# A change to a kernel

A Trainium2 kernel in raw Bass. Each change is traced through the code before it is run; then its result is given, and at the end why.

## The inputs

From the reference program:

~~~python
D_MODEL = 1024
BATCH = 1
SEQ = 1024
DEPTH = 1
HEAD_DIM = 64
N_HEADS_A = 8
N_HEADS_B = 4
N_HEADS_MEM = 4
W_A = N_HEADS_A * HEAD_DIM
W_B = N_HEADS_B * HEAD_DIM
W_M = N_HEADS_MEM * HEAD_DIM
MIX_WIDTH = W_A + W_B + W_M
DILATED_PATTERNS = ((128, 1), (512, 4), (2048, 16))
N_IDX_HEADS = 8
IDX_DIM = 64
TOPK_MAX = 256
N_MEM = 256
Q_BLOCK = 128
RMS_EPS = 1e-6
SPLIT_SIZES = (W_A, W_A, W_A, W_B, HEAD_DIM, HEAD_DIM, W_M, MIX_WIDTH,
               N_IDX_HEADS * IDX_DIM, IDX_DIM, N_IDX_HEADS)
IN_COLS = W_A * 3 + W_B + 2 * HEAD_DIM + W_M + MIX_WIDTH + N_IDX_HEADS * IDX_DIM + IDX_DIM + N_IDX_HEADS
kernel_name = "hybrid_dilated_dsa_memory_block"
_drawn_inputs = setup_inputs
def setup_inputs(seed: int = 0) -> dict:
    key = jax.random.key(seed)
    ks = jax.random.split(key, 8)
    f32 = jnp.float32
    x = jax.random.normal(ks[0], (BATCH, SEQ, D_MODEL), f32)
    mem = jax.random.normal(ks[1], (BATCH, N_MEM, D_MODEL), f32)
    g_in = 1.0 + 0.01 * jax.random.normal(ks[2], (DEPTH, D_MODEL), f32)
    g_mem = 1.0 + 0.01 * jax.random.normal(ks[3], (DEPTH, D_MODEL), f32)
    w_in = jax.random.normal(ks[4], (DEPTH, D_MODEL, IN_COLS), f32) * (D_MODEL ** -0.5)
    w_mem_kv = jax.random.normal(ks[5], (DEPTH, D_MODEL, 2 * W_M), f32) * (D_MODEL ** -0.5)
    w_out = jax.random.normal(ks[6], (DEPTH, MIX_WIDTH, D_MODEL), f32) * (MIX_WIDTH ** -0.5)
    g_final = 1.0 + 0.01 * jax.random.normal(ks[7], (D_MODEL,), f32)
    return {"x": x, "mem": mem, "g_in": g_in, "g_mem": g_mem, "w_in": w_in,
            "w_mem_kv": w_mem_kv, "w_out": w_out, "g_final": g_final}
def setup_inputs(seed=0):
    import zlib
    import numpy as np
    out = dict(_drawn_inputs(seed))
    spreads = {}
    factors = {'g_in': 4.214, 'g_mem': 8.0, 'g_final': 5.722}
    for name, (base, spread) in spreads.items():
        noise = np.random.default_rng([zlib.crc32(name.encode()), seed]).standard_normal(out[name].shape)
        drawn = base * np.exp(spread * noise) if base else spread * noise
        out[name] = __import__('jax').numpy.asarray(drawn.astype(out[name].dtype))
    for name, factor in factors.items():
        out[name] = (out[name] * factor).astype(out[name].dtype)
    return out
~~~

## The kernel

This version passes the check below. Parts that the changes do not touch are left out, as marked.

~~~python
import math
from contextlib import ExitStack
import numpy as np
import concourse.bass as bass
from concourse import mybir
F32 = mybir.dt.float32
F32R = mybir.dt.float32r
ALU = mybir.AluOpType
ACT = mybir.ActivationFunctionType
AX_X = mybir.AxisListType.X
P = 128
T = 1024
D = 1024
KD = D // P
NT = T // P
N_MEM = 256
MT = N_MEM // P
DH = 64
HALF = 512
H_A, H_B, H_M, H_I = 8, 4, 4, 8
TOPK = 256
FIRST_TOPK = TOPK // P
# ... lines 23 to 33 left out
PAIRS = [("M", 0, 6), ("M", 1, 7), ("A", 0, 0), ("A", 1, 1), ("A", 2, 2), ("A", 3, 3), ("B", 0, 4), ("B", 1, 5)]
NP = len(PAIRS)
STEPS = NP * NT
GATES_WITH = {NP - 3: [NP - 3, NP - 1], NP - 1: []}
def w_tiles():
    def q_tile(p):
        g, j, _ = PAIRS[p]
        return "q", p, [({"A": C_QA, "B": C_QB, "M": C_QM}[g] + P * j, P)]
# ... lines 42 to 44 left out
    for p, (g, j, f) in enumerate(PAIRS):
        follows = PAIRS[p + 1][:2] if p + 1 < NP else None
        if follows and follows[0] == "A":
# ... lines 48 to 57 stand in the diff
W_OF = {(what, p): n for n, (what, p, _) in enumerate(W_TILES)}
# ... lines 59 to 64 stand in the diff
    return -(DH ** -0.5) / (slope_of(p, a) if PAIRS[p][0] == "B" else 1.0)
LAST_GATE_AT = [(NP - 3, 4), (NP - 3, 5)]
# ... lines 67 to 76 left out
CHUNK0 = [sum(len(chunks(q)) for q in range(s)) for s in range(STEPS + 1)]
def projection_of_step(s):
# ... lines 79 to 84 stand in the diff
        return W_OF["gate", NP - 1], LAST_GATE_AT.index((p, i))
# ... lines 86 to 98 stand in the diff
        return None
    w, b = projection_of_step(s - 1)
# ... lines 101 to 104 left out
IDX_TILES = list(range(FIRST_TOPK, NT))
# ... lines 106 to 132 left out
def build_program(nc, x, mem, g_in, g_mem, w_in, w_mem, w_out, g_final, dist_tab, a_tab, out):
    with ExitStack() as ctx:
        def sb(name, shape, dt=F32):
            return ctx.enter_context(nc.sbuf_tensor(name, shape, dt))
        def sem(name):
            return ctx.enter_context(nc.semaphore(name))
        h_hi = sb("h_hi", [P, KD, T], F32R)
        h_lo = sb("h_lo", [P, KD, T], F32R)
        w_hl = sb("w_hl", [P, 2, 2, KD, P], F32R)
        w_raw = sb("w_raw", [P, KD, P])
        qk = sb("qk", [P, 8, T], F32R)
        kk_b = sb("kk_b", [P, 2, T], F32R)
        v_sb = sb("v_sb", [P, 2, NT, P])
        vT = sb("vT", [P, HALF])
        gate = sb("gate", [P, T])
        v_b = sb("v_b", [P, NT, DH])
        w_i = sb("w_i", [P, NT, H_I])
        bias = sb("bias", [P, 2, T])
# ... lines 151 to 157 stand in the diff
        linv = sb("linv", [P, 4, 2, DH])
        nmax = sb("nmax", [P, 2, 2])
        picked = sb("picked", [P, T])
# ... lines 161 to 163 left out
        reach = sb("reach", [P, len(IDX_TILES)])
        failed = sb("failed", [P, 1], mybir.dt.int32)
        stat = sb("stat", [P, 5, MT + NT])
# ... lines 167 to 172 stand in the diff
                 bias[:, 0, :], bias[:, 1, :], prob[:, 1, 0, :], prob[:, 1, 1, :]]
        q_m = v_sb[:, 1, :, :].rearrange("p t f -> p (t f)")
        memT = v_sb[:, :, :, :].rearrange("p a b c -> p (a b c)").rearrange("p (k m) -> p k m", k=KD)
        wm_raw = probT[:, :, :, :, :].rearrange("p a b c d -> p (a b c d)").rearrange("p (a k m) -> p a k m", a=2, k=KD)
        relu = [prob[:, 0, 0, :], prob[:, 0, 1, :], prob[:, 1, 0, :], prob[:, 1, 1, :]]
        w_iT = [vT[0:H_I, :], v_b[0:H_I, :, :].rearrange("p t f -> p (t f)")]
        k_m = bias[:, 0, 0:2 * N_MEM].rearrange("p (a m) -> p a m", a=2)
# ... lines 180 to 191 stand in the diff
        idx_ps = [s_ps[0][:, :], s_ps[1][:, :], pt_both[:, :, :, :].rearrange("p a b c -> p (a b c)")]
        o_ps = ctx.enter_context(nc.psum_tensor("o_ps", [P, HALF], F32))
        j_ps = ctx.enter_context(nc.psum_tensor("j_ps", [P, HALF], F32))
# ... lines 195 to 232 left out
        mask_ready = sem("mask_ready")
        bias_in = sem("bias_in")
        scored = [sem("scored_a"), sem("scored_b")]
        biased = [sem("biased_a"), sem("biased_b")]
        prob_ready = [sem("prob_ready_a"), sem("prob_ready_b")]
        pt_done = [sem("pt_done_a"), sem("pt_done_b")]
        pt_ready = [sem("pt_ready_a"), sem("pt_ready_b")]
        pv_done = sem("pv_done")
# ... lines 241 to 243 left out
        og_ready = sem("og_ready")
        og_stored = [sem("og_stored0"), sem("og_stored1")]
        mixed_in = [sem("mixed_in0"), sem("mixed_in1")]
        wo_in = [sem(f"wo_in{n}") for n in range(WO_ROOMS)]
        wo_hi_ready = sem("wo_hi_ready")
        wo_lo_ready = [sem("wo_lo_ready0"), sem("wo_lo_ready1")]
        gf_in = sem("gf_in")
# ... lines 251 to 264 stand in the diff
        mem_t = mem.rearrange("b (t p) d -> (b t) p d", p=P)
        w_k = w_in.rearrange("l (k p) c -> (l p) k c", p=P)
# ... lines 267 to 269 left out
        def gates(p):
            return gate[:, :] if p < NP - 1 else v_sb[:, 0, :, :].rearrange("p t f -> p (t f)")
# ... lines 272 to 277 left out
        uses = [("w", w, b) for b in range(2) for w in range(2)] + [("wturn", 0, 0)]
# ... lines 279 to 287 left out
        for m, (kind, _, _) in enumerate(uses):
            if m < n_pre:
                bank_ids.append(2 if kind == "wturn" else sum(b < 2 for b in bank_ids) % 2)
            else:
                s = steps_of_uses[m - n_pre]
# ... lines 293 to 298 stand in the diff
            return what in ("kIwI", "qI", "k", "kvB") or (what == "q" and PAIRS[p][0] != "M")
        def splits(m):
# ... lines 301 to 303 left out
        def wait_evacuated(eng, m):
            eng.wait_ge(j_free, m + 1)
            if splits(m + 1):
                eng.wait_ge(j_split, splits(m + 1))
# ... lines 308 to 311 left out
        def _(sp):
# ... lines 313 to 338 left out
            sp.dma_start(dist[:, :], dist_tab).then_inc(consts_in, 16)
# ... lines 340 to 349 left out
            def store_mixed(p, g):
                cut = slice(HALF * g, HALF * g + HALF)
# ... lines 352 to 358 stand in the diff
                    sp.wait_ge(wo_hi_ready, n - WO_ROOMS + 1)
                    sp.wait_ge(wo_lo_ready[(n - WO_ROOMS) % 2], (n - WO_ROOMS) // 2 + 1)
# ... lines 361 to 373 stand in the diff
                if i == 0 and PAIRS[p][0] == "A":
                    for a in range(2):
                        sp.wait_ge(biased[a], s)
# ... lines 377 to 427 stand in the diff
        def _(pool):
            pool.memset(ident[:, :], 0.0).then_inc(ident_ready, 1)
# ... lines 430 to 432 left out
            def split_lo(w):
                pool.wait_ge(w_hi_ready, w + 1)
                n = width(w)
                pool.tensor_tensor(w_hl[:, w % 2, 1, :, 0:n], w_raw[:, :, 0:n],
                                   w_hl[:, w % 2, 0, :, 0:n].bitcast(F32), ALU.subtract).then_inc(w_lo_ready, 1)
# ... lines 438 to 441 left out
            def mask_diagonal(n):
                pool.wait_ge(reach_ready, n + 1)
                i = IDX_TILES[n]
# ... lines 445 to 450 stand in the diff
            split_lo(PRE_W + 1)
# ... lines 452 to 454 left out
            for s in range(STEPS):
                p, i = pair_of_step(s)
                if i == 0 and 1 <= p <= len(IDX_TILES):
# ... lines 458 to 463 left out
                    pool.tensor_scalar(x_slice(t), picked[:, n - 1::-1], -2e38, BIG,
                                       ALU.is_le, ALU.mult).then_inc(half_mask, 1)
                    masks += 1
                    pool.wait_ge(half_mask, masks)
                    pool.tensor_tensor(x_slice(t), x_slice(t), dist_slice(t), ALU.add).then_inc(mask_ready, 1)
# ... lines 469 to 473 left out
                for n in [n for n in wo_of_step(s) if n % 2 == 0]:
# ... lines 475 to 495 stand in the diff
            squares = [0]
            def square_sum(r):
# ... lines 498 to 501 left out
                act.activation(junk, x_raw[r], ACT.Square, accum_out=stat[:, 0, r:r + 1]).then_inc(squares_ready, 1)
            roots = [0]
            def root(a, b):
                act.wait_ge(var_ready, roots[0] + 1)
                roots[0] += 1
                act.activation(stat[:, 2, a:b], stat[:, 1, a:b], ACT.Sqrt).then_inc(root_ready, 1)
# ... lines 508 to 513 left out
            def evacuate(m):
# ... lines 515 to 526 left out
                else:
                    what, p, _ = W_TILES[w]
# ... lines 529 to 540 left out
                    elif what == "v":
                        last = act.activation(vT[:, :], bank[:, :], ACT.Copy)
# ... lines 543 to 553 stand in the diff
                        elif p >= 1:
                            act.wait_ge(og_stored[b], 16 * p)
                        last = act.activation(gates(p)[:, cut], bank[:, :], ACT.Copy)
                last.then_inc(j_free, 1)
                if m in key_uses:
                    act.wait_ge(j_free, m + 1)
                    act.activation(kk_b[DH:P, 0, cut], kk_b[0:DH, 0, cut].bitcast(F32), ACT.Copy).then_inc(k_copied, 1)
                if kind == "w" and W_TILES[w][0] == "gate" and b == 1:
                    act.wait_ge(j_free, m + 1)
                    act.activation(gates(W_TILES[w][1]), gates(W_TILES[w][1]), ACT.Silu).then_inc(gate_ready, 1)
            def high(v):
                half, k = v // KD, v % KD
                act.wait_ge(turned, v + 1)
                act.activation(h_hi[:, k, HALF * half:HALF * half + HALF], turn_banks[v % 6], ACT.Copy,
                               scale=g_cols[:, k:k + 1]).then_inc(hi_ready, 1)
# ... lines 569 to 617 left out
            evacuate(m + 2)
# ... lines 619 to 633 stand in the diff
                act.wait_ge(pt_done[0], g + 1)
                if g >= 2:
                    act.wait_ge(pv_done, g - 1)
                n = len(chunks(s)[c])
                act.activation(probT[:, g % 2, 0, 0:n, :], pt_ps[0][:, 0:n, :], ACT.Copy).then_inc(pt_ready[0], 1)
            def keep_values(p, b):
# ... lines 640 to 642 left out
                act.activation(dst, pt_ps[0][:, :, 0:n], ACT.Copy).then_inc(v_kept, 1)
            def exponent(s, a):
# ... lines 645 to 647 left out
                act.activation(prob[:, a, s % 2, 0:n], prob[:, a, s % 2, 0:n], ACT.Exp, scale=-1.0,
                               bias=nmax[:, a, s % 2:s % 2 + 1],
                               accum_out=lsum[:, p % 2, i, a:a + 1]).then_inc(prob_ready[a], 1)
            for s in range(STEPS + 1):
# ... lines 652 to 658 left out
                if s < STEPS:
# ... lines 660 to 667 left out
                    for n in wo_of_step(s):
# ... lines 669 to 701 stand in the diff
            def link(ins):
# ... lines 703 to 705 left out
            def variance(a, b, ready):
                dve.tensor_scalar(stat[:, 1, a:b], stat[:, 0, a:b], 1.0 / D, EPS, ALU.mult, ALU.add).then_inc(ready, 1)
# ... lines 708 to 714 left out
            def low(v):
                half, k = v // KD, v % KD
                dve.wait_ge(hi_ready, v + 1)
                at = (slice(None), k, slice(HALF * half, HALF * half + HALF))
# ... lines 719 to 750 left out
            def split_low(m):
                _, w, b = uses[m]
                bank = bank_of(m)
                what, p, _ = W_TILES[w]
                cut = slice(HALF * b, HALF * b + HALF)
                dve.wait_ge(j_free, m + 1)
                def part(dst, rows, hi, scale=1.0):
                    return dve.scalar_tensor_tensor(out=dst, in0=bank[rows, :], scalar=scale, in1=hi.bitcast(F32),
                                                    op0=ALU.mult, op1=ALU.subtract)
                lower, upper, both = slice(0, DH), slice(DH, P), slice(0, P)
# ... lines 761 to 766 left out
                elif what == "qI":
                    part(q_i[upper, 2 * p, cut], lower, q_i[lower, 2 * p, cut], DH ** -0.5)
                    last = part(q_i[lower, 2 * p + 1, cut], upper, q_i[upper, 2 * p + 1, cut], DH ** -0.5)
# ... lines 770 to 777 stand in the diff
                low(v)
# ... lines 779 to 892 left out
            def invert_sums(p, g):
# ... lines 894 to 897 left out
                dve.tensor_copy(linv[:, :, :, :], inverse.unsqueeze(3).broadcast_to([P, 4, 2, DH])).then_inc(linv_ready, 1)
                groups[0] += 1
            def finish_group(p, g):
                dve.wait_ge(gate_ready, sum(w <= W_OF["gate", p] for (what, _), w in W_OF.items() if what == "gate"))
                dve.wait_ge(linv_turned, groups[0])
                cut = slice(HALF * g, HALF * g + HALF)
                dve.tensor_tensor(gates(p)[:, cut], pt_ps[0][:, :, :].rearrange("p a b -> p (a b)"),
                                  gates(p)[:, cut], ALU.mult).then_inc(linv_used, 1)
# ... lines 906 to 920 stand in the diff
                if s >= 1:
# ... lines 922 to 926 left out
                if s < STEPS:
                    if i == 0 and 1 <= p <= len(IDX_TILES):
                        settle(IDX_TILES[p - 1])
# ... lines 930 to 944 stand in the diff
                    dve.wait_ge(wo_hi_ready, n + 1)
                    dve.tensor_tensor(wo_lo[:, n, :], wo_raw[n % WO_ROOMS],
# ... lines 947 to 966 stand in the diff
            def turn(v):
# ... lines 968 to 975 left out
            def turn_mem(n):
# ... lines 977 to 979 left out
                for a in range(2):
                    for t in range(MT):
                        at = N_MEM * a + P * t
# ... lines 983 to 1042 left out
            def product(banks, q_hi, q_lo, k_hi, k_lo, i):
                tile = slice(P * i, P * i + P)
                last = [None, None]
                for c in range(0, P * (i + 1), HALF):
                    keys = slice(c, min(c + HALF, P * (i + 1)))
                    for n, (q, k) in enumerate([(q_hi, k_hi), (q_lo, k_hi), (q_hi, k_lo)]):
                        for a in range(2):
                            rows = slice(DH * a, DH * a + DH)
                            last[a] = pe.matmul(banks[a][:, keys], q[rows, tile], k[rows, keys],
                                                start=(n == 0), stop=(n == 2))
                return last
# ... lines 1054 to 1080 left out
            def scores(s):
                p, i = pair_of_step(s)
                g = PAIRS[p][0]
                if i % 4 == 0:
                    wait_evacuated(pe, use_number["w", W_OF["q", p], i // 4])
                    if ("kvB", p) in W_OF:
                        pe.wait_ge(k_copied, key_uses.index(use_number["w", W_OF["kvB", p], i // 4]) + 1)
# ... lines 1088 to 1093 stand in the diff
                else:
                    for a in range(2):
                        pe.wait_ge(biased[a], s)
                if g == "M":
                    last = []
                    for a in range(2):
                        rows = slice(DH * a, DH * a + DH)
                        last += [pe.matmul(s_ps[a][:, 0:N_MEM], q_m[rows, P * i:P * i + P], k_m[rows, PAIRS[p][1], :],
                                           start=True, stop=True)]
                elif g == "A":
# ... lines 1104 to 1110 stand in the diff
                g = CHUNK0[s] + c
                for a in range(2):
# ... lines 1113 to 1121 left out
                    last.then_inc(pt_done[a], 1)
            def values(s, c):
                p, i = pair_of_step(s)
                g = CHUNK0[s] + c
                pr, j = PAIRS[p][0], PAIRS[p][1]
                for a in range(2):
                    pe.wait_ge(pt_ready[a], g + 1)
                if i % 4 == 0 and c == 0 and (p, i // 4) in V_TURNS:
                    pe.wait_ge(v_kept, v_turns_before(p, i // 4) + 1)
                if i % 4 == 0 and c == 0 and s >= 4:
                    pe.wait_ge(og_ready, s // 4)
                at = slice(P * (i % 4), P * (i % 4) + P)
                nk = key_tiles(s)
                for n, k in enumerate(chunks(s)[c]):
                    for a in range(2):
                        if pr == "A":
                            v = v_sb[:, p % 2, k, DH * a:DH * a + DH]
                        elif pr == "B":
                            v = v_b[:, k, :]
                        else:
                            v = v_m[:, k, P * j + DH * a:P * j + DH * a + DH]
                        last = pe.matmul(o_ps[DH * a:DH * a + DH, at], v, probT[:, g % 2, a, n, :],
                                         start=(k == 0), stop=(k == nk - 1))
                last.then_inc(pv_done, 1)
            def turn_values(s):
                p, b = v_turn_of_step(s)
                pe.wait_ge(j_free, use_number["w", *projection_of_step(s - 1)] + 1)
                pe.wait_ge(pt_ready[0], CHUNK0[s])
# ... lines 1150 to 1155 left out
            def turn_sums(s):
                p, i = pair_of_step(s)
                pe.wait_ge(linv_ready, s // 4 + 1)
                pe.wait_ge(pt_ready[0], CHUNK0[s + 1])
# ... lines 1160 to 1191 stand in the diff
                    turn_prob(s - 1, 0)
                two = s >= 1 and len(chunks(s - 1)) == 2
# ... lines 1194 to 1211 left out
                if s >= 1 and (s - 1) % 4 == 3:
                    turn_sums(s - 1)
# ... lines 1214 to 1222 stand in the diff
def window_tables():
    d, _ = distance_table()
# ... lines 1225 to 1249 left out
~~~

## The check

Each version is built for the chip and then run in the instruction-level simulator with its race detector on. The run must end, and the outputs must be finite and agree with the reference within bounds. A version can fail by a data race, a semaphore race, a deadlock, NaN or inf, wrong values, a read of memory that it has not written, or a refusal by the build. The simulator fills memory that was never written with NaN and refuses most reads of bytes that still belong to an earlier tile. The race detector takes semaphore waits and drains, with what follows from them, as order. Queue order serves between TensorE's matmuls and transposes, except in the row-tile case below; on another engine it does not order a compute instruction's write after an earlier compute instruction's read, whatever the distance. It also counts as data races, when nothing orders them, two engines on one PSUM bank and 32-partition quadrant, reads included; two matmuls from different row tiles of one tiling mode into one bank and quadrant; and two Pool instructions in which different Q7 cores both read or both write the same 16 partitions, the cores being counted from each operand's start partition. A wait on an engine's compute instruction covers its earlier compute instructions. Most reads of SBUF or PSUM bytes last written under another tensor's name are refused, padding included.

## Change 1, to the kernel above

~~~diff
--- before.py
+++ after.py
@@ -48,10 +48,12 @@
             out += [("k", p + 1, [(C_KA + P * follows[1], P)])]
         if follows == ("B", 0):
             out += [("kvB", p + 1, [(C_KB, DH), (C_VB, DH)])]
+        if p == NP - 2:
+            out += [q_tile(p + 1)]
         out += [("gate", q, [(C_GATE + P * PAIRS[q][2], P)]) for q in GATES_WITH.get(p, [p])]
         if follows and follows[0] == "A":
             out += [("v", p + 1, [(C_VA + P * follows[1], P)])]
-        if follows:
+        if follows and p < NP - 2:
             out += [q_tile(p + 1)]
     return out
 W_TILES = w_tiles()
@@ -59,6 +61,7 @@
 N_W = len(W_TILES)
 PRE_W = W_OF["q", 0] + 1
 SLOT = {"k": 0, "kvB": 0, "gate": 2, "v": 4, "q": 6}
+Q_SLOT = [0] * (NP - 1) + [2]
 def slope_of(p, a):
     return 2.0 ** (-8.0 * (2 * PAIRS[p][1] + a + 1) / H_B)
 def query_scale(p, a):
@@ -79,6 +82,8 @@
     p, i = pair_of_step(s)
     for what, at in SLOT.items():
         w = W_OF.get((what, p if what == "gate" else p + 1))
+        if (what, p) == ("q", NP - 2):
+            at = 0
         if w is not None and w >= PRE_W and i in (at, at + 1) and (what, p) != ("gate", NP - 1):
             return w, i - at
     if (p, i) in LAST_GATE_AT:
@@ -86,13 +91,35 @@
     return None
 def coming(s):
     return min([projection_of_step(q)[0] for q in range(s, STEPS) if projection_of_step(q)], default=N_W)
-WO_PER_STEP = [3, 2, 2, 1]
+WO_PER_STEP = [2, 2, 2, 2]
+WO_FIRST = STEPS - NT - len(WO_PER_STEP)
 WO_ROOMS = 3
-EARLY = NT // 2
-EARLY_OUT = {STEPS - 3: (None, (0, 0), None), STEPS - 2: ((0, 1), (1, 0), None),
-             STEPS - 1: ((1, 1), (2, 0), None), STEPS: ((2, 1), (3, 0), (3, 1))}
+OUT_TILES = [4, 5, 6, 7, 0, 1, 2, 3]
+OUT_UNITS = [(t, b) for t in OUT_TILES for b in range(2)]
+LATE = [4, 5, 6, 7]
+FILL_OUT = {STEPS - 8: (None, None, (4, 0)),
+            STEPS - 7: ((4, 1), None, (5, 0)),
+            STEPS - 6: ((5, 1), None, (6, 0)),
+            STEPS - 5: ((6, 1), None, (7, 0)),
+            STEPS - 4: ((7, 1), None, (0, 0)),
+            STEPS - 3: ((0, 1), (1, 0), None),
+            STEPS - 2: ((1, 1), (2, 0), None),
+            STEPS - 1: ((2, 1), None, None),
+            STEPS: ((3, 0), None, (3, 1))}
+LENT_OUT = [(4, 0), (5, 0), (6, 0)]
+MIX_AT = {STEPS - NT - 3: [0], STEPS - NT - 2: [1], STEPS - 7: [2], STEPS - 6: [3],
+          STEPS - 5: [4], STEPS - 4: [5], STEPS - 3: [6], STEPS - 2: [7]}
+PART_AT = {STEPS - NT - 3: (NP - 2, 0), STEPS - NT: (NP - 2, 1), STEPS - 4: (NP - 1, 0), STEPS: (NP - 1, 1)}
+PARTS = list(PART_AT.values())
+PART_SLOT = {NP - 2: 6, NP - 1: 4}
+def unit_number(t, b):
+    return OUT_UNITS.index((t, b))
+def unit_before(t, b):
+    u, lent = unit_number(t, b), (t, b) in LENT_OUT
+    same = [unit_number(*q) for q in OUT_UNITS[:u] if (q in LENT_OUT) == lent]
+    return same[-1] + 1 if same else 0
 def wo_of_step(s):
-    at = s - (STEPS - NT)
+    at = s - WO_FIRST
     return range(sum(WO_PER_STEP[:at]), sum(WO_PER_STEP[:at + 1])) if 0 <= at < len(WO_PER_STEP) else range(0)
 def v_turn_of_step(s):
     if s == 0 or projection_of_step(s - 1) is None:
@@ -151,7 +178,7 @@
         prob = sb("prob", [P, 2, 2, T])
         probT = sb("probT", [P, 2, 2, 4, P])
         idx = sb("idx", [P, X_COLS])
-        mixed_dram = nc.dram_tensor("mixed_scratch", (NP - 1, P, T), F32, kind="Internal").ap()
+        mixed_dram = nc.dram_tensor("mixed_scratch", (NP - 2, P, T), F32, kind="Internal").ap()
         dist = sb("dist", [P, T])
         ident = sb("ident", [P, P])
         lsum = sb("lsum", [P, 2, NT, 2])
@@ -167,6 +194,7 @@
         g_rows = sb("g_rows", [2 * KD, P])
         g_cols = sb("g_cols", [P, 2 * KD])
         rungs = sb("rungs", [P, 2, HALVINGS + 1])
+        gf_row = sb("gf_row", [P, D])
         q_i = qk[:, :, :]
         kk_i = kk_b[:, :, :]
         x_raw = [idx[:, 0:T], idx[:, T:2 * T], idx[:, 2 * T:3 * T], idx[:, 3 * T:4 * T], picked[:, :], dist[:, :],
@@ -180,12 +208,11 @@
         v_m = picked[:, T - 2 * N_MEM:T].rearrange("p (t f) -> p t f", t=MT)
         vmT = vT[:, 0:2 * N_MEM].rearrange("p (a m) -> p a m", a=2)
         wo_hi, wo_lo = h_hi, h_lo
-        wo_raw = [bias[:, 0, :], bias[:, 1, :], w_raw[:, :, :].rearrange("p k m -> p (k m)")]
-        y_rows = [gate[:, :], v_sb[:, 1, :, :].rearrange("p t f -> p (t f)"), dist[:, :], picked[:, :],
-                  prob[:, 0, 0, :], prob[:, 1, 0, :], prob[:, 0, 1, :], prob[:, 1, 1, :]]
-        gf_row = idx[:, 0:T]
-        sq_junk = qk[:, 2, :]
-        mixed = [bias[:, b, 0:(NP - 1) * P].rearrange("p (q t) -> p q t", q=NP - 1) for b in range(2)]
+        wo_raw = [v_sb[:, 1, :, :].rearrange("p t f -> p (t f)"), picked[:, :],
+                  w_raw[:, :, :].rearrange("p k m -> p (k m)")]
+        y_rows = [gate[:, :], idx[:, 0:T], idx[:, T:2 * T], idx[:, 2 * T:3 * T], *wo_raw, dist[:, :]]
+        sq_junk = qk[:, 0, :]
+        mixed = [bias[:, b, 0:(NP - 2) * P].rearrange("p (q t) -> p q t", q=NP - 2) for b in range(2)]
         s_ps = [ctx.enter_context(nc.psum_tensor(f"s_ps{a}", [P, T], F32)) for a in range(2)]
         pt_both = ctx.enter_context(nc.psum_tensor("pt_ps", [P, 2, 4, P], F32))
         pt_ps = [pt_both[:, a, :, :] for a in range(2)]
@@ -251,14 +278,18 @@
         xr_in = [sem(f"xr_in{t}") for t in range(NT)]
         mix_hi_ready = sem("mix_hi_ready")
         mix_lo_ready = sem("mix_lo_ready")
-        last_hi_ready = sem("last_hi_ready")
-        last_lo_ready = sem("last_lo_ready")
+        part_hi_ready = sem("part_hi_ready")
+        part_lo_ready = sem("part_lo_ready")
+        last_added = sem("last_added")
+        y_scaled = sem("y_scaled")
+        y_inverse = sem("y_inverse")
         out_done = sem("out_done")
         y_added = sem("y_added")
         ysq_ready = sem("ysq_ready")
         yvar_ready = sem("yvar_ready")
         yroot_ready = sem("yroot_ready")
         y_final = sem("y_final")
+        y_final_pool = sem("y_final_pool")
         stored = sem("stored")
         dve_seq = sem("dve_seq")
         x_t = x.rearrange("b (t p) d -> (b t) p d", p=P)
@@ -293,6 +324,8 @@
                 bank_ids.append(3 if key_tiles(s) <= 4 and s % 2 == 0 else 0)
         def bank_of(m):
             return [j_ps[:, :], o_ps[:, :], turn_banks[4], s_ps[0][:, HALF:T]][bank_ids[m]]
+        def out_bank(t, b):
+            return s_ps[0][:, HALF:T] if (t, b) in LENT_OUT else j_ps[:, :]
         def is_split(m):
             kind, w, _ = uses[m]
             what, p, _ = W_TILES[w] if kind == "w" else (None, None, None)
@@ -352,7 +385,11 @@
                 sp.wait_ge(og_ready, 2 * p + g + 1)
                 sp.dma_start(mixed_dram[p][:, cut], gates(p)[:, cut]).then_inc(og_stored[g], 16)
             def load_wo(n):
-                if n == WO_ROOMS - 1:
+                if n == 0:
+                    sp.wait_ge(pv_done, CHUNK0[STEPS - 2 * NT])
+                if n == 1:
+                    sp.wait_ge(mask_ready, len(IDX_TILES))
+                if n == 2:
                     sp.wait_ge(w_hi_ready, N_W)
                     sp.wait_ge(w_lo_ready, N_W)
                 if n >= WO_ROOMS:
@@ -361,13 +398,17 @@
                 sp.dma_start(wo_raw[n % WO_ROOMS], wo_k[PAIRS[n][2]]).then_inc(wo_in[n % WO_ROOMS], 16)
             def load_residual(t):
                 sp.dma_start(y_rows[t], x_t[t]).then_inc(xr_in[t], 16)
-            def load_mixed(t):
-                sp.wait_ge(og_stored[t // EARLY], 16 * (NP - 1))
-                if t >= 2:
-                    sp.wait_ge(mix_hi_ready, t - 1)
-                    sp.wait_ge(mix_lo_ready, t - 1)
-                sp.dma_start(mixed[t % 2], mixed_dram[:, :, P * t:P * t + P].rearrange("q p t -> p q t")) \
-                    .then_inc(mixed_in[t % 2], 16)
+            def load_mixed(n):
+                t = OUT_TILES[n]
+                if n < 2:
+                    for a in range(2):
+                        sp.wait_ge(biased[a], STEPS - 2 * NT)
+                sp.wait_ge(og_stored[t // 4], 16 * (NP - 2))
+                if n >= 2:
+                    sp.wait_ge(mix_hi_ready, n - 1)
+                    sp.wait_ge(mix_lo_ready, n - 1)
+                sp.dma_start(mixed[n % 2], mixed_dram[:, :, P * t:P * t + P].rearrange("q p t -> p q t")) \
+                    .then_inc(mixed_in[n % 2], 16)
             load_ahead(PRE_W + 3)
             for s in range(STEPS):
                 p, i = pair_of_step(s)
@@ -377,51 +418,46 @@
                         if PAIRS[p - 1][0] == "M":
                             sp.wait_ge(biased[1 - a], s)
                         sp.dma_start(bias[:, a, :], a_tab[2 * PAIRS[p][1] + a]).then_inc(bias_in, 16)
-                if s == (NP - 1) * NT:
-                    load_wo(2)
-                if s >= 1 and i % 4 == 0 and s <= (NP - 1) * NT:
+                if s >= 1 and i % 4 == 0 and s <= (NP - 2) * NT:
                     store_mixed((s - 1) // NT, (s - 1) % NT // 4)
                 load_ahead(coming(s) + 3)
-                last = s - (STEPS - NT)
-                if last == -NT:
+                at = s - (STEPS - 2 * NT)
+                if at == 1:
                     load_wo(0)
                     load_wo(1)
-                if last >= 0:
-                    for n in wo_of_step(s):
-                        if WO_ROOMS <= n + WO_ROOMS - 1 < NP:
-                            load_wo(n + WO_ROOMS - 1)
-                if last == 4:
+                if at == 2:
+                    load_wo(2)
+                    load_mixed(0)
+                    load_mixed(1)
+                for n in wo_of_step(s):
+                    if n + WO_ROOMS < NP:
+                        load_wo(n + WO_ROOMS)
+                if at == NT - 1:
+                    sp.dma_start(gf_row[:, :], g_final.unsqueeze(0).broadcast_to([P, D])).then_inc(gf_in, 16)
                     for b in range(2):
                         sp.wait_ge(wo_lo_ready[b], NP // 2)
-                        load_mixed(b)
-                    for g in range(2):
-                        sp.wait_ge(og_stored[g], 16 * (NP - 1))
+                    for t in LATE[:WO_ROOMS]:
+                        load_residual(t)
+                if at == NT + 1:
+                    load_mixed(2)
+                    for a in range(2):
+                        sp.wait_ge(biased[a], STEPS - NT + FIRST_TOPK)
+                    load_residual(7)
+                    sp.wait_ge(part_lo_ready, 2)
                     load_residual(0)
-                    sp.wait_ge(pv_done, CHUNK0[STEPS - 2 * NT])
-                    load_residual(1)
+                    load_mixed(3)
+                if NT + 2 <= at < NT + 6:
+                    load_mixed(at - NT + 2)
+                if at >= NT + 5:
                     for a in range(2):
                         sp.wait_ge(biased[a], s)
-                    load_residual(2)
-                    sp.wait_ge(mask_ready, len(IDX_TILES))
-                    load_residual(3)
-                if last == 5:
-                    for a in range(2):
-                        sp.wait_ge(biased[a], s)
-                    sp.dma_start(gf_row, g_final.unsqueeze(0).broadcast_to([P, D])).then_inc(gf_in, 16)
-                if last == 6:
-                    load_mixed(2)
+                    load_residual(at - NT - 4)
             assert next_w == N_W
-            for parity in range(2):
-                for a in range(2):
-                    sp.wait_ge(pt_done[a], CHUNK0[STEPS - 1 + parity])
-                    load_residual(EARLY + 2 * parity + a)
-                load_mixed(3 + parity)
-            load_mixed(5)
-            load_mixed(6)
-            for t in range(NT):
-                if t == EARLY:
-                    load_mixed(7)
-                sp.wait_ge(y_final, t + 1)
+            for t in (0, 1, 4, 2, 5, 3, 6, 7):
+                if t in LATE:
+                    sp.wait_ge(y_final, LATE.index(t) + 1)
+                else:
+                    sp.wait_ge(y_final_pool, t + 1)
                 sp.dma_start(out_t[t], y_rows[t]).then_inc(stored, 16)
             sp.wait_ge(stored, 16 * NT)
         @block.gpsimd
@@ -445,6 +481,16 @@
                 diagonal = x_slice(i)[:, P * i:P * (i + 1)]
                 pool.affine_select(out=diagonal, in_=diagonal, compare_op=ALU.is_ge, fill=-BIG, base=0,
                                    pattern=[[-1, P]], channel_multiplier=1).then_inc(idx_masked, 1)
+            def mix_lo(n):
+                pool.wait_ge(mix_hi_ready, n + 1)
+                pool.tensor_tensor(w_hl[:, n % 2, 1, 0:NP - 2, :], mixed[n % 2],
+                                   w_hl[:, n % 2, 0, 0:NP - 2, :].bitcast(F32), ALU.subtract).then_inc(mix_lo_ready, 1)
+            def part_lo(s):
+                p, g = PART_AT[s]
+                tokens = slice(HALF * g, HALF * g + HALF)
+                pool.wait_ge(part_hi_ready, PARTS.index((p, g)) + 1)
+                pool.tensor_tensor(qk[:, PART_SLOT[p] + 1, tokens], gates(p)[:, tokens],
+                                   qk[:, PART_SLOT[p], tokens].bitcast(F32), ALU.subtract).then_inc(part_lo_ready, 1)
             for w in range(PRE_W + 1):
                 split_lo(w)
             mask_diagonal(0)
@@ -475,21 +521,14 @@
                     pool.wait_ge(wo_hi_ready, n + 1)
                     pool.tensor_tensor(wo_lo[:, n, :], wo_raw[n % WO_ROOMS],
                                        wo_hi[:, n, :].bitcast(F32), ALU.subtract).then_inc(wo_lo_ready[0], 1)
-            def mix_lo(t):
-                pool.wait_ge(mix_hi_ready, t + 1)
-                pool.tensor_tensor(w_hl[:, t % 2, 1, 0:NP - 1, :], mixed[t % 2],
-                                   w_hl[:, t % 2, 0, 0:NP - 1, :].bitcast(F32), ALU.subtract).then_inc(mix_lo_ready, 1)
-            def last_lo(t):
-                pool.wait_ge(last_hi_ready, t + 1)
-                pool.tensor_tensor(w_hl[:, t % 2, 1, NP - 1, :], gates(NP - 1)[:, P * t:P * t + P],
-                                   w_hl[:, t % 2, 0, NP - 1, :].bitcast(F32), ALU.subtract).then_inc(last_lo_ready, 1)
-            mix_lo(0)
-            mix_lo(1)
-            last_lo(0)
-            last_lo(1)
-            for t in range(2, NT):
-                mix_lo(t)
-                last_lo(t)
+                for n in MIX_AT.get(s, []):
+                    mix_lo(n)
+                if s in PART_AT:
+                    part_lo(s)
+            pool.wait_ge(gf_in, 16)
+            for t in range(4):
+                pool.wait_ge(y_scaled, t + 1)
+                pool.tensor_tensor(y_rows[t], y_rows[t], gf_row[:, :], ALU.mult).then_inc(y_final_pool, 1)
         @block.scalar
         def _(act):
             junk = prob[:, 0, 0, :]
@@ -543,11 +582,12 @@
                     elif what == "q" and PAIRS[p][0] == "M":
                         last = act.activation(q_m[:, cut], bank[:, :], ACT.Copy, scale=query_scale(p, 0))
                     elif what == "q" and PAIRS[p][0] == "A":
-                        last = act.activation(qk[:, 0, cut], bank[:, :], ACT.Copy, scale=query_scale(p, 0))
+                        last = act.activation(qk[:, Q_SLOT[p], cut], bank[:, :], ACT.Copy, scale=query_scale(p, 0))
                     elif what == "q":
                         for a in range(2):
                             rows = slice(DH * a, DH * a + DH)
-                            last = act.activation(qk[rows, 0, cut], bank[rows, :], ACT.Copy, scale=query_scale(p, a))
+                            last = act.activation(qk[rows, Q_SLOT[p], cut], bank[rows, :], ACT.Copy,
+                                                  scale=query_scale(p, a))
                     else:
                         if p == NP - 1:
                             act.wait_ge(pv_done, CHUNK0[(NP - 3) * NT])
@@ -619,15 +659,27 @@
             split_hi(PRE_W + 1)
             m += 3
             assert m == n_pre
-            def mix_hi(t):
-                act.wait_ge(mixed_in[t % 2], 16 * (t // 2 + 1))
-                if t >= 2:
-                    act.wait_ge(out_done, 2 * (t - 1))
-                act.activation(w_hl[:, t % 2, 0, 0:NP - 1, :], mixed[t % 2], ACT.Copy).then_inc(mix_hi_ready, 1)
-            def last_hi(t):
-                act.wait_ge(og_ready, 2 * (NP - 1) + t // EARLY + 1)
-                act.activation(w_hl[:, t % 2, 0, NP - 1, :], gates(NP - 1)[:, P * t:P * t + P],
-                               ACT.Copy).then_inc(last_hi_ready, 1)
+            def mix_hi(n):
+                act.wait_ge(mixed_in[n % 2], 16 * (n // 2 + 1))
+                if n >= 2:
+                    act.wait_ge(out_done, 2 * (n - 1))
+                act.activation(w_hl[:, n % 2, 0, 0:NP - 2, :], mixed[n % 2], ACT.Copy).then_inc(mix_hi_ready, 1)
+            def part_hi(s):
+                p, g = PART_AT[s]
+                tokens = slice(HALF * g, HALF * g + HALF)
+                act.wait_ge(og_ready, 2 * p + g + 1)
+                act.activation(qk[:, PART_SLOT[p], tokens], gates(p)[:, tokens], ACT.Copy).then_inc(part_hi_ready, 1)
+            def square_row(t):
+                if t in LATE:
+                    act.wait_ge(last_added, LATE.index(t) + 1)
+                else:
+                    act.wait_ge(y_added, unit_number(t, 1) + 1)
+                if t >= 1:
+                    act.wait_ge(ysq_ready, t)
+                act.activation(sq_junk, y_rows[t], ACT.Square, accum_out=stat[:, 0, t:t + 1]).then_inc(ysq_ready, 1)
+            def y_root(n, a, b):
+                act.wait_ge(yvar_ready, n + 1)
+                act.activation(stat[:, 2, a:b], stat[:, 1, a:b], ACT.Sqrt).then_inc(yroot_ready, 1)
             next_w = PRE_W + 2
             def copy_probT(s, c):
                 g = CHUNK0[s] + c
@@ -669,33 +721,33 @@
                         act.wait_ge(wo_in[n % WO_ROOMS], 16 * (n // WO_ROOMS + 1))
                         act.wait_ge(j_done, projected(N_W - 1))
                         act.activation(wo_hi[:, n, :], wo_raw[n % WO_ROOMS], ACT.Copy).then_inc(wo_hi_ready, 1)
-                if s == STEPS - 4:
+                if s in MIX_AT and s < STEPS - NT:
                     act.wait_ge(j_done, projected(N_W - 1))
-                    mix_hi(0)
-                    mix_hi(1)
-                if s == STEPS - 3:
-                    last_hi(0)
-                    last_hi(1)
-                if s in (STEPS - 2, STEPS - 1):
-                    mix_hi(s - STEPS + 4)
-                    last_hi(s - STEPS + 4)
+                for n in MIX_AT.get(s, []):
+                    mix_hi(n)
+                if s in PART_AT:
+                    part_hi(s)
+                if STEPS - 2 <= s < STEPS:
+                    square_row(s - STEPS + 2)
             assert m == len(uses)
-            def square_row(t):
-                act.wait_ge(y_added, 2 * t + 2)
-                if t >= 1:
-                    act.wait_ge(ysq_ready, t)
-                act.activation(sq_junk, y_rows[t], ACT.Square, accum_out=stat[:, 0, t:t + 1]).then_inc(ysq_ready, 1)
-            def y_root(n, a, b):
-                act.wait_ge(yvar_ready, n + 1)
-                act.activation(stat[:, 2, a:b], stat[:, 1, a:b], ACT.Sqrt).then_inc(yroot_ready, 1)
-            for t in range(NT):
-                if t + 4 < EARLY + 2 or t >= EARLY and t + 2 < NT:
-                    ahead = t + 4 if t < EARLY else t + 2
-                    mix_hi(ahead)
-                    last_hi(ahead)
-                square_row(t)
-                if t >= EARLY - 1:
-                    y_root(t - EARLY + 1, 0 if t < EARLY else t, t + 1)
+            square_row(2)
+            square_row(3)
+            y_root(0, 0, 4)
+            def scale_row(t):
+                act.activation(y_rows[t], y_rows[t], ACT.Copy, scale=stat[:, 3, t:t + 1]).then_inc(y_scaled, 1)
+            act.wait_ge(y_inverse, 1)
+            scale_row(0)
+            scale_row(1)
+            square_row(4)
+            y_root(1, 4, 5)
+            scale_row(2)
+            square_row(5)
+            y_root(2, 5, 6)
+            scale_row(3)
+            square_row(6)
+            y_root(3, 6, 7)
+            square_row(7)
+            y_root(4, 7, 8)
         @block.vector
         def _(dve):
             chain = [0]
@@ -770,8 +822,9 @@
                 elif PAIRS[p][0] == "A":
                     last = part(qk[both, 1, cut], both, qk[both, 0, cut], query_scale(p, 0))
                 else:
-                    part(qk[lower, 1, cut], lower, qk[lower, 0, cut], query_scale(p, 0))
-                    last = part(qk[upper, 1, cut], upper, qk[upper, 0, cut], query_scale(p, 1))
+                    hi, lo = qk[:, Q_SLOT[p], cut], qk[:, Q_SLOT[p] + 1, cut]
+                    part(lo[lower, :], lower, hi[lower, :], query_scale(p, 0))
+                    last = part(lo[upper, :], upper, hi[upper, :], query_scale(p, 1))
                 last.then_inc(j_split, 1)
             split_low(0)
             for v in range(KD, 2 * KD):
@@ -906,15 +959,19 @@
                 dve.wait_ge(linv_used, groups[0])
                 dve.wait_ge(pv_done, CHUNK0[p * NT + 4 * g + 4])
                 dve.tensor_tensor(gates(p)[:, cut], o_ps[:, :], gates(p)[:, cut], ALU.mult).then_inc(og_ready, 1)
-            def add_residual(t, b):
-                bank = j_ps[:, :] if t < EARLY else s_ps[t % 2][:, HALF * b:HALF * b + HALF]
+            def add_out(t, b):
                 row = y_rows[t][:, HALF * b:HALF * b + HALF]
-                dve.wait_ge(out_done, 2 * t + b + 1)
+                dve.wait_ge(out_done, unit_number(t, b) + 1)
                 dve.wait_ge(xr_in[t], 16)
-                dve.tensor_tensor(row, bank, row, ALU.add).then_inc(y_added, 1)
+                dve.tensor_tensor(row, out_bank(t, b), row, ALU.add).then_inc(y_added, 1)
+            def add_last(n):
+                row = y_rows[LATE[n]]
+                dve.wait_ge(out_done, len(OUT_UNITS) + n + 1)
+                dve.wait_ge(y_added, unit_number(LATE[n], 1) + 1)
+                dve.tensor_tensor(row, s_ps[n % 2][:, :], row, ALU.add).then_inc(last_added, 1)
             for s in range(STEPS + 1):
                 p, i = pair_of_step(s)
-                early = EARLY_OUT.get(s, (None, None, None))
+                early = FILL_OUT.get(s, (None, None, None))
                 if s < STEPS:
                     add_bias(s, 0)
                     add_bias(s, 1)
@@ -930,15 +987,15 @@
                     if i >= 1 and p < len(IDX_TILES):
                         choose_slots(p, CHOICE_SLOTS[2 * i - 2])
                 if early[0]:
-                    add_residual(*early[0])
+                    add_out(*early[0])
                 if s >= 1 and len(chunks(s - 1)) == 2:
                     copy_probT(s - 1, 1)
                 if early[1]:
-                    add_residual(*early[1])
+                    add_out(*early[1])
                 if s >= 1 and (s - 1) % 4 == 3:
                     finish_group(pair_of_step(s - 1)[0], (s - 1) % NT // 4)
                 if early[2]:
-                    add_residual(*early[2])
+                    add_out(*early[2])
                 if s < STEPS and projection_of_step(s) and is_split(use_number["w", *projection_of_step(s)]):
                     split_low(use_number["w", *projection_of_step(s)])
                 for n in [n for n in wo_of_step(s) if n % 2 == 1]:
@@ -947,20 +1004,26 @@
                                       wo_hi[:, n, :].bitcast(F32), ALU.subtract).then_inc(wo_lo_ready[1], 1)
                 if s < STEPS and i >= 1 and p < len(IDX_TILES):
                     choose_slots(p, CHOICE_SLOTS[2 * i - 1])
-            def final_norm(n, a, b):
+            def start_norm(n, a, b):
                 dve.wait_ge(ysq_ready, b)
                 variance(a, b, yvar_ready)
                 dve.wait_ge(yroot_ready, n + 1)
                 inverse_root(a, b)
-                for t in range(a, b):
-                    dve.scalar_tensor_tensor(out=y_rows[t], in0=y_rows[t], scalar=stat[:, 3, t:t + 1], in1=gf_row,
-                                             op0=ALU.mult, op1=ALU.mult).then_inc(y_final, 1)
+            def final_norm(t):
+                dve.scalar_tensor_tensor(out=y_rows[t], in0=y_rows[t], scalar=stat[:, 3, t:t + 1], in1=gf_row[:, :],
+                                         op0=ALU.mult, op1=ALU.mult).then_inc(y_final, 1)
+            add_last(0)
+            start_norm(0, 0, 4)
+            dve.drain().then_inc(y_inverse, 1)
+            add_last(1)
+            add_last(2)
             dve.wait_ge(gf_in, 16)
-            final_norm(0, 0, EARLY)
-            for t in range(EARLY, NT):
-                add_residual(t, 0)
-                add_residual(t, 1)
-                final_norm(t - EARLY + 1, t, t + 1)
+            start_norm(1, 4, 5)
+            final_norm(4)
+            add_last(3)
+            for n in range(1, 4):
+                start_norm(n + 1, LATE[n], LATE[n] + 1)
+                final_norm(LATE[n])
         @block.tensor
         def _(pe):
             pe.wait_ge(ident_ready, 2)
@@ -1088,6 +1151,8 @@
                 if s >= 1 and key_tiles(s) > 4 >= key_tiles(s - 1):
                     lent = [m for m, b in enumerate(bank_ids) if b == 3 and steps_of_uses[m - n_pre] < s]
                     wait_evacuated(pe, lent[-1])
+                    if p == NP - 1:
+                        pe.wait_ge(y_added, unit_number(*LENT_OUT[-1]) + 1)
                 if s == 0:
                     pe.wait_ge(j_free, n_pre)
                     pe.wait_ge(relu_ready, len(IDX_UNITS))
@@ -1104,7 +1169,8 @@
                     slot = K_SLOT[p % 2]
                     last = product(s_ps, qk[:, 0, :], qk[:, 1, :], qk[:, slot, :], qk[:, slot + 1, :], i)
                 else:
-                    last = product(s_ps, qk[:, 0, :], qk[:, 1, :], kk_b[:, 0, :], kk_b[:, 1, :], i)
+                    q = Q_SLOT[p]
+                    last = product(s_ps, qk[:, q, :], qk[:, q + 1, :], kk_b[:, 0, :], kk_b[:, 1, :], i)
                 for a in range(2):
                     last[a].then_inc(scored[a], 1)
             def turn_prob(s, c):
@@ -1160,32 +1226,52 @@
                 for c in range(4):
                     last = pe.transpose(pt_ps[0][:, c, :], linv[:, c, :, :].rearrange("p a f -> p (a f)"), ident[:, :])
                 last.then_inc(linv_turned, 1)
+            def parts_of(p, t, b):
+                at = slice(P * t, P * t + P)
+                hi, lo = qk[:, PART_SLOT[p], at], qk[:, PART_SLOT[p] + 1, at]
+                halves = slice(HALF * b, HALF * b + HALF)
+                return [(hi, wo_hi[:, p, halves]), (hi, wo_lo[:, p, halves]), (lo, wo_hi[:, p, halves])]
             def project_out(t, b):
-                if (t, b) == (0, 0):
-                    wait_evacuated(pe, len(uses) - 1)
+                n = OUT_TILES.index(t)
+                cut = slice(HALF * b, HALF * b + HALF)
+                bank = out_bank(t, b)
+                if n == 0 and b == 0:
                     pe.wait_ge(wo_hi_ready, NP)
                     for half in range(2):
                         pe.wait_ge(wo_lo_ready[half], NP // 2)
-                elif t < EARLY:
-                    pe.wait_ge(y_added, 2 * t + b)
-                elif t < EARLY + 2:
-                    pe.wait_ge(biased[t % 2], STEPS)
+                    for a in range(2):
+                        pe.wait_ge(biased[a], STEPS - NT)
+                if unit_before(t, b):
+                    pe.wait_ge(y_added, unit_before(t, b))
                 else:
-                    pe.wait_ge(y_added, 2 * (t - 2) + b + 1)
+                    wait_evacuated(pe, len(uses) - 1)
                 if b == 0:
-                    pe.wait_ge(mix_lo_ready, t + 1)
-                    pe.wait_ge(last_lo_ready, t + 1)
-                hi, lo = w_hl[:, t % 2, 0], w_hl[:, t % 2, 1]
+                    pe.wait_ge(mix_lo_ready, n + 1)
+                hi, lo = w_hl[:, n % 2, 0], w_hl[:, n % 2, 1]
                 passes = [(hi, wo_hi), (hi, wo_lo), (lo, wo_hi)]
-                cut = slice(HALF * b, HALF * b + HALF)
-                bank = j_ps[:, :] if t < EARLY else s_ps[t % 2][:, cut]
-                for p in range(NP):
+                for p in range(NP - 2):
                     for q, (a, c) in enumerate(passes):
-                        last = pe.matmul(bank, a[:, p, :], c[:, p, cut],
-                                         start=(p == 0 and q == 0), stop=(p == NP - 1 and q == 2))
+                        pe.matmul(bank, a[:, p, :], c[:, p, cut], start=(p == 0 and q == 0), stop=False)
+                pairs = [NP - 2] + ([] if t in LATE else [NP - 1])
+                for p in pairs:
+                    pe.wait_ge(part_lo_ready, PARTS.index((p, t // 4)) + 1)
+                    for q, (a, c) in enumerate(parts_of(p, t, b)):
+                        last = pe.matmul(bank, a, c, start=False, stop=(p == pairs[-1] and q == 2))
+                last.then_inc(out_done, 1)
+            def project_last(n):
+                t = LATE[n]
+                if n == 0:
+                    pe.wait_ge(part_lo_ready, len(PARTS))
+                    for a in range(2):
+                        pe.wait_ge(biased[a], STEPS)
+                if n >= 2:
+                    pe.wait_ge(last_added, n - 1)
+                for b in range(2):
+                    for q, (a, c) in enumerate(parts_of(NP - 1, t, b)):
+                        last = pe.matmul(s_ps[n % 2][:, HALF * b:HALF * b + HALF], a, c, start=(q == 0), stop=(q == 2))
                 last.then_inc(out_done, 1)
             for s in range(STEPS + 1):
-                early = EARLY_OUT.get(s, (None, None, None))
+                early = FILL_OUT.get(s, (None, None, None))
                 if s < STEPS:
                     scores(s)
                 if s >= 1:
@@ -1214,9 +1300,8 @@
                 if early[2]:
                     project_out(*early[2])
             assert m == len(uses)
-            for t in range(EARLY, NT):
-                for b in range(2):
-                    project_out(t, b)
+            for n in range(len(LATE)):
+                project_last(n)
 def distance_table():
     d = np.arange(P)[:, None] + (T - P) - np.arange(T)[None, :]
     return d, np.where(d >= 0, d, BIG).astype(np.float32)
~~~

### Trace

1. The diff, hunk by hunk.
- W_TILES: the q tile of pair 7 moves ahead of gate 6. `Q_SLOT` puts it in qk slots 2/3, and `projection_of_step` puts it at steps 48, 49.
- Schedule tables: `WO_PER_STEP`, `FILL_OUT`, `MIX_AT`, `PART_AT`, `unit_before`.
- Buffers: `mixed_dram` has 6 pairs. `gf_row` is new (4 KiB). `wo_raw` is v_sb[1], picked and w_raw. `y_rows` is gate, three idx ranges, the three wo_raw and dist. `sq_junk` is qk slot 0.
- Semaphores: part_*, last_added, y_scaled, y_inverse, y_final_pool. `out_bank` gives j_ps or s_ps[0] upper.
- SP: all late loads and stores. Pool: mix_lo, part_lo, final multiply. ACT: mix_hi, part_hi, square, root, scale. DVE: add_out, add_last, norms. PE: project_out, project_last, the step 60 wait, Q_SLOT.

2. Projection order. Pair 5 lists kvB6, gate5, gate7, q6 at steps 40/41, 42/43, 44/45 (`LAST_GATE_AT`), 46/47. Pair 6 lists q7, gate6. With `at = 0`, q7 takes 48/49, and gate6 takes 50/51. Tile order and step order agree. Pair 7 projects nothing.

3. Does q7 in qk slots 2/3 overwrite keys of an A pair? Its evacuation waits for a projection issued after scores(47) on TensorE, and a wait on a compute instruction covers its engine's earlier compute instructions. Pair 6 keeps reading slots 0/1, and scores(56) waits `use_number["w", W_OF["q", 7], 0]`, then reads `Q_SLOT[7]` = 2. Closed.

4. Banks. Step 48 has one key tile, so q7 half 0 goes to s_ps[0] upper. scores(48) has already waited `biased[a] >= 48`. The last projection (step 51) uses j_ps, and scores(52) waits on the lent use of step 50.

5. Space. Bytes per partition: h_hi 32768, h_lo 32768, w_hl 16384, w_raw 4096, qk 32768, kk_b 8192, v_sb 8192, vT 2048, gate 4096, v_b 2048, w_i 256, bias 8192, prob 16384, probT 8192, idx 16896 (if X_COLS is 4224), dist 4096, ident 512, lsum 128, linv 2048, picked 4096. That is 204160. Named small ones add about 1000, and gf_row 4096, giving about 209250. The Trainium skill's SBUF page leaves about 208 KiB. About 3600 remain for the few left-out lines, whose sizes are not printed.

6. wo loads. load_wo(0) at step 49 writes v_sb[1] after `pv_done >= CHUNK0[48]`, which ends pair 5's values. Pair 6 uses v_b. load_wo(1) writes picked after `mask_ready >= 6`, the last mask made from picked. load_wo(2) waits for both splits of all weights. Step 52 issues 3 and 4, step 53 issues 5 and 6, step 54 issues 7. n=3 waits wo_hi 1 and wo_lo[0] 1; n=7 waits wo_hi 5 and wo_lo[0] 3. ACT converts two per step at 52..55 and first waits for the last projection, so h_hi is free. No cycle.

7. Mixed loads. store_mixed runs to s=48, storing (5,1) last, so six stores per half give `16 * (NP - 2)` = 96. load_mixed(0), (1) write bias after `biased >= 48`, when the last A pair is done. The old code also put wo_raw in bias during pair 6, so B steps do not read it. mix_hi(2) at step 57 needs out_done 2, which is (4,1), first in TensorE's step 57. mix_hi(3) at 58 needs 4, unit (5,1) at 58. mix_hi(5) at 60 needs 8, unit (7,1) at 60. mix_hi(7) at 62 needs 12, unit (1,1) at 62. Each is early[0] of its own step, and none of those units needs the mix that waits for it. (6,0) at 58 needs mix_lo 3, made at 57; (3,0) at 64 needs 8, made at 62.

8. Parts. PARTS is (6,0), (6,1), (7,0), (7,1). finish_group(6,1) on DVE at step 56 gives og_ready 14. part_hi(56) waits 14, and part_lo makes 2. project_out(4,0), early[2] of step 56, waits 2. DVE runs finish_group before add_out(4,0), and TensorE runs turn_sums before early[2]. (0,0) at step 60 waits 3, with finish_group(7,0) at 60. Is the slot of a part still read by scores? Slots 6/7 and 4/5 are outside q slots 0..3, and A keys ended at 47. Closed.

9. Accumulators. Unit numbers are (4,0)=0, (4,1)=1, (5,0)=2, (5,1)=3, (6,0)=4, (6,1)=5, (7,0)=6. Waits on y_added: (4,1) none, so it waits evacuation of the last use; (5,0) 1; (5,1) 2; (6,0) 3; (6,1) 4; (7,0) 6. DVE adds in the same order, so counts match units. s_ps[0] upper is free at (4,0) by `biased >= 56`. scores(57..59) use at most 512 keys, the lower bank. scores(60) waits y_added 5, after (6,0). No shared bank at once.

10. Residual rows. 4, 5, 6 load at step 55 after both wo_lo counts reach 4, so nobody reads wo_raw. 7 (dist) waits biased 58, past steps 56, 57. Later B tiles add from x_slice; its layout is left out. 0 (gate) waits part_lo 2, after ACT's and Pool's reads of pair 6. The stored copies of earlier pairs finished before gate 6 was evacuated (`og_stored[b], 16 * p`).

11. Do rows 1, 2, 3 in idx overwrite masks still needed? The old code loaded gf_row into idx[:, 0:T] after biased 61, so columns below 1024 are dead then, which fits ascending slices of 384, 512, 640, 768, 896, 1024 columns. Row 1 waits 61. Row 2 (1024..2047) touches tiles 4, 5 and waits 62. Row 3 (2048..3071) touches tiles 5, 6, waits 63. Tile 7 starts at 3200. The uses come at steps 61 (early[1]), 62 and 64. SP at 61 first needs mix_lo 6, made at step 60. Closed.

12. Last products. project_last(0) waits part_lo 4 and biased 64; n=2 and 3 wait last_added 1 and 2. Each bank gets `start=(q == 0)` on its own half. add_last waits out_done 17..20, above the 16 units, and adds pair 7, which project_out left out for tiles 4..7. Every pair enters each tile once.

13. Norm tail. ACT squares 0..3, y_root(0) waits yvar 1. DVE does add_last(0), start_norm(0), then `dve.drain().then_inc(y_inverse, 1)`. ACT scales 0, 1, squares 4 (last_added 1). DVE goes through add_last(1), (2) to start_norm(1), which waits ysq 5. ACT's root 2 needs yvar 3, after add_last(3), whose product needs only last_added 2. No cycle. scale_row overwrites what square_row read: y_inverse follows ysq 4, which closes it. Pool waits gf_in and y_scaled, and reads SBUF only. sq_junk on slot 0 starts at step 62, long after scores(55), ordered through y_added and out_done; successive writes wait ysq. SP stores rows 0..3 on y_final_pool, others on y_final, each with one producer.

14. Weighing. No count mismatches, every reused buffer has a covering wait, and fresh names are written before being read. The riskiest new access is the residual load into idx while masks remain, closed by `sp.wait_ge(biased[a], s)` with the column ranges of step 11. The lent s_ps[0] bank comes next, closed by the y_added wait in scores(60). What remains open is only left-out lines (small tensors, slice layout). The forecast is a pass.

Verdict before the run: it passes the check (chance of passing: 87 in 100).

### Result

The version deadlocked.

~~~text
DeadlockException: Deadlock detected!
simulate(): machine quiescent with 12 timeline(s) still parked — deadlock:
  The program has branches, so an instruction said to be still to come may never run.
  Core 0: PE is stuck at I-8611 (EventSemaphore, just before kernel.py:1271): part_lo_ready (Sem185) is 3 and must be >= 4. Everything found on this core that adds to it has run; PL I-462 (TensorTensor, kernel.py:492) is the last in program order.
  Core 0: ACT is stuck at I-1582 (Activation, kernel.py:682): yvar_ready (Sem192) is 0 and must be >= 1. DVE I-3630 (TensorScalarPtr, kernel.py:759) would add 1, but comes 2 instructions after I-3627, where DVE is stuck; 4 more instructions would add to it.
  Core 0: DVE is stuck at I-3627 (EventSemaphore, just before kernel.py:971): out_done (Sem189) is 16 and must be >= 17. PE I-8617 (Matmult, kernel.py:1271) woul
~~~

## Trying a fix

The message, cut inside its DVE line, shows PE before `project_last(0)` wanting `part_lo_ready` at 4 and finding 3, with nothing left to add to it. `PARTS` has four entries, the last from `STEPS: (NP - 1, 1)` in `PART_AT`. ACT loops over `range(STEPS + 1)` and runs `part_hi(STEPS)`, but the Pool loop is `for s in range(STEPS):`, so its new `if s in PART_AT:` sees only three keys. Without that product, `out_done` stays at 16, DVE's `add_last(0)` wants 17, and ACT waits for `yvar_ready`. Step 12 took part_lo 4 for granted. A repair can issue the fourth `part_lo` after the Pool loop and before the wait on `y_scaled`. Extending the loop would also run its other bodies at `STEPS`. `MIX_AT` ends at `STEPS - 2`, and PE and DVE reach `FILL_OUT[STEPS]`, so no sibling slip shows.

~~~diff
--- before.py
+++ after.py
@@ -526,4 +526,5 @@
                 if s in PART_AT:
                     part_lo(s)
+            part_lo(STEPS)
             pool.wait_ge(gf_in, 16)
             for t in range(4):
~~~

The added call waits `part_hi_ready` 4, which ACT supplies after `og_ready` 16, and raises `part_lo_ready` to 4. It writes the upper half of `qk` slot 5, which `project_last` then reads; no space is added. The tail then runs for the first time: `last_added`, `y_scaled`, `y_final_pool` and the roots count out without a cycle. A hidden race there, or in left-out lines such as `inverse_root`, is the remaining risk, and looks moderate. Chance of passing: 85 in 100.

The patched version passed the check.

The passing run confirms the missing fourth `part_lo`; its forecast's count held. The patched version was not run on a chip. The patch cures the fault and gives up nothing. "would also run its other bodies at `STEPS`" overstates: `wo_of_step(STEPS)` is empty, `MIX_AT` lacks that key, and the `1 <= p <= len(IDX_TILES)` body is likely skipped. That is inferred, since `pair_of_step` and lines 469 to 473 of Pool's loop are left out. Widening Pool's loop by one is therefore likely another place to mend, untested.

## Why change 1 failed

The rule is plain counting in the code: a wait for 4 on a semaphore that gets 3 increments never passes. The Trainium skill's page on debugging hangs names unsatisfiable semaphore waits as a cause, so a chip would hang too.

Before the change Pool issued `mix_lo` and `last_lo` after its loop, once for each tile up to `NT`, so the count did not depend on where `for s in range(STEPS):` ends.

The trace in hindsight. Step 8 went wrong. It lists PARTS with four entries and does not follow the fourth through to its product. Step 12 then states "project_last(0) waits part_lo 4" without counting who makes the fourth. Setting Pool's printed loop bound beside those of ACT, DVE and TensorE, and adding up Pool's `part_lo` calls over steps 0 to 63, would have shown the gap.

Step 13's "No cycle" was beside the point, since a missing increment hangs without one. Step 14's "No count mismatches" is false. So is its "What remains open is only left-out lines", since the gap lies in Pool's printed loop. Step 12's "Every pair enters each tile once" fails with it, since TensorE stops before pair 7 enters tiles 4 to 7. Step 9's list of units stops at (7,0) and leaves out (7,1) and tiles 0 to 3, but the numbers it gives are right.

The pass of the patched version bears out the tail's other counts in steps 12 and 13.

To carry over. When per-step work is moved into a table keyed by step, check each engine's own loop bound against the table's last key, and count the increments that each engine really issues against the largest wait.
